# Giving the last expert pair of each layer sixteen weight homes instead of twelve

A Trainium2 kernel in raw Bass, reviewed for correctness before it was run.

## The reference

~~~python
import math
import jax
import jax.numpy as jnp
from jax import lax
import numpy as np
D_MODEL = 2048
BATCH = 1
SEQ = 256
DEPTH = 2
MIX_WIDTH = D_MODEL
SWA_WIDTH = MIX_WIDTH // 2
DN_WIDTH = MIX_WIDTH - SWA_WIDTH
HEAD_DIM = 64
N_Q_HEADS = SWA_WIDTH // HEAD_DIM
KV_GROUP = 8
N_KV_HEADS = N_Q_HEADS // KV_GROUP
WINDOW = 128
BLOCK = 128
ROPE_THETA = 10000.0
DN_HEAD_DIM = 128
DN_HEADS = DN_WIDTH // DN_HEAD_DIM
CONV_WIDTH = 4
CHUNK = 64
N_EXPERTS = 16
N_GROUPS = 4
EXPERTS_PER_GROUP = N_EXPERTS // N_GROUPS
TOP_K = 2
D_EXPERT = D_MODEL // 4
ALPHA = (2 * DEPTH) ** 0.25
BETA_INIT = (8 * DEPTH) ** -0.25
LN_EPS = 1e-5
RMS_EPS = 1e-6
SWA_KV_DIM = N_KV_HEADS * HEAD_DIM
DN_QKV_DIM = 3 * DN_WIDTH
PROJ_SIZES = (SWA_WIDTH, SWA_KV_DIM, SWA_KV_DIM, DN_QKV_DIM, DN_WIDTH, DN_HEADS, DN_HEADS)
PROJ_DIM = sum(PROJ_SIZES)
kernel_name = "hymba_swa_sink_gdn_grouped_moe_deepnorm"
def layer_norm(x, g, b):
    xf = x.astype(jnp.float32)
    mu = jnp.mean(xf, axis=-1, keepdims=True)
    xc = xf - mu
    var = jnp.mean(xc * xc, axis=-1, keepdims=True)
    return (xc * lax.rsqrt(var + LN_EPS) * g.astype(jnp.float32) + b.astype(jnp.float32)).astype(x.dtype)
def rope_tables(positions):
    inv_freq = 1.0 / (ROPE_THETA ** (jnp.arange(0, HEAD_DIM, 2, dtype=jnp.float32) / HEAD_DIM))
    ang = positions.astype(jnp.float32)[..., None] * inv_freq
    return jnp.cos(ang), jnp.sin(ang)
def apply_rope(x, cos, sin):
    xf = x.astype(jnp.float32)
    x1, x2 = jnp.split(xf, 2, axis=-1)
    c = cos[:, :, None, :]
    s = sin[:, :, None, :]
    return jnp.concatenate([x1 * c - x2 * s, x2 * c + x1 * s], axis=-1).astype(x.dtype)
def sliding_window_attention(q, k, v, sinks):
    B, S = q.shape[0], q.shape[1]
    nb = S // BLOCK
    qb = q.reshape(B, nb, BLOCK, N_KV_HEADS, KV_GROUP, HEAD_DIM)
    pad = ((0, 0), (BLOCK, 0), (0, 0), (0, 0))
    kp = jnp.pad(k, pad).reshape(B, nb + 1, BLOCK, N_KV_HEADS, HEAD_DIM)
    vp = jnp.pad(v, pad).reshape(B, nb + 1, BLOCK, N_KV_HEADS, HEAD_DIM)
    kb = jnp.concatenate([kp[:, :-1], kp[:, 1:]], axis=2)
    vb = jnp.concatenate([vp[:, :-1], vp[:, 1:]], axis=2)
    s = jnp.einsum('bnqhgd,bnkhd->bnhgqk', qb, kb).astype(jnp.float32) * (HEAD_DIM ** -0.5)
    qpos = jnp.arange(BLOCK)[:, None] + BLOCK
    kpos = jnp.arange(2 * BLOCK)[None, :]
    rel = qpos - kpos
    band = (rel >= 0) & (rel < WINDOW)
    not_pad = (jnp.arange(nb)[:, None, None] > 0) | (kpos >= BLOCK)[None]
    valid = band[None] & not_pad
    s = jnp.where(valid[None, :, None, None], s, -jnp.inf)
    sink = jnp.broadcast_to(
        sinks.astype(jnp.float32).reshape(N_KV_HEADS, KV_GROUP)[None, None, :, :, None, None],
        s.shape[:-1] + (1,))
    p = jax.nn.softmax(jnp.concatenate([s, sink], axis=-1), axis=-1)[..., :-1]
    o = jnp.einsum('bnhgqk,bnkhd->bnqhgd', p.astype(v.dtype), vb)
    return o.reshape(B, S, N_Q_HEADS * HEAD_DIM)
def causal_depthwise_conv(x, w):
    C = x.shape[-1]
    return lax.conv_general_dilated(
        x, w[:, None, :].astype(x.dtype), window_strides=(1,),
        padding=[(CONV_WIDTH - 1, 0)], dimension_numbers=('NWC', 'WIO', 'NWC'),
        feature_group_count=C)
def l2norm(x):
    return x * lax.rsqrt(jnp.sum(x * x, axis=-1, keepdims=True) + RMS_EPS)
def gated_delta_rule(q, k, v, g, beta):
    B, S, H, DK = q.shape
    DV = v.shape[-1]
    n = S // CHUNK
    def chunk(t):
        return t.reshape(B, n, CHUNK, H, -1).transpose(0, 3, 1, 2, 4)
    q, k, v = chunk(q), chunk(k), chunk(v)
    g = g.reshape(B, n, CHUNK, H).transpose(0, 3, 1, 2)
    beta = beta.reshape(B, n, CHUNK, H).transpose(0, 3, 1, 2)
    gc = jnp.cumsum(g, axis=-1)
    idx = jnp.arange(CHUNK)
    causal = idx[:, None] >= idx[None, :]
    strict = idx[:, None] > idx[None, :]
    decay = jnp.exp(jnp.where(causal, gc[..., :, None] - gc[..., None, :], -jnp.inf))
    kb = k * beta[..., None]
    vb = v * beta[..., None]
    L = jnp.where(strict, jnp.einsum('bhncd,bhnsd->bhncs', kb, k) * decay, 0.0)
    eye = jnp.eye(CHUNK, dtype=L.dtype)
    T = lax.linalg.triangular_solve(eye + L, jnp.broadcast_to(eye, L.shape),
                                    left_side=True, lower=True, unit_diagonal=True)
    u = jnp.einsum('bhncs,bhnsv->bhncv', T, vb)
    w = jnp.einsum('bhncs,bhnsk->bhnck', T, kb * jnp.exp(gc)[..., None])
    a_qk = jnp.where(causal, jnp.einsum('bhncd,bhnsd->bhncs', q, k) * decay, 0.0)
    qg = q * jnp.exp(gc)[..., None]
    kd = k * jnp.exp(gc[..., -1:] - gc)[..., None]
    glast = jnp.exp(gc[..., -1])
    xs = tuple(jnp.moveaxis(t, 2, 0) for t in (u, w, a_qk, qg, kd, glast))
    def step(state, inp):
        u_i, w_i, a_i, qg_i, kd_i, gl_i = inp
        v_new = u_i - jnp.einsum('bhck,bhkv->bhcv', w_i, state)
        o_i = jnp.einsum('bhck,bhkv->bhcv', qg_i, state) + jnp.einsum('bhcs,bhsv->bhcv', a_i, v_new)
        state = state * gl_i[..., None, None] + jnp.einsum('bhck,bhcv->bhkv', kd_i, v_new)
        return state, o_i
    s0 = jnp.zeros((B, H, DK, DV), jnp.float32)
    _, o = lax.scan(step, s0, xs)
    return o.transpose(1, 0, 3, 2, 4).reshape(B, S, H, DV)
def hybrid_mixer(h, w_in, sinks, conv_w, a_log, dt_bias, dn_norm_w, w_out, cos, sin):
    B, S, _ = h.shape
    proj = h @ w_in
    cuts = []
    off = 0
    for size in PROJ_SIZES[:-1]:
        off += size
        cuts.append(off)
    sq, sk, sv, dn_qkv, dn_z, dn_a, dn_b = jnp.split(proj, cuts, axis=-1)
    sq = apply_rope(sq.reshape(B, S, N_Q_HEADS, HEAD_DIM), cos, sin)
    sk = apply_rope(sk.reshape(B, S, N_KV_HEADS, HEAD_DIM), cos, sin)
    sv = sv.reshape(B, S, N_KV_HEADS, HEAD_DIM)
    attn_out = sliding_window_attention(sq, sk, sv, sinks)
    dn_qkv = jax.nn.silu(causal_depthwise_conv(dn_qkv, conv_w)).astype(jnp.float32)
    dq, dk, dv = jnp.split(dn_qkv, 3, axis=-1)
    dq = l2norm(dq.reshape(B, S, DN_HEADS, DN_HEAD_DIM)) * (DN_HEAD_DIM ** -0.5)
    dk = l2norm(dk.reshape(B, S, DN_HEADS, DN_HEAD_DIM))
    dv = dv.reshape(B, S, DN_HEADS, DN_HEAD_DIM)
    beta = jax.nn.sigmoid(dn_b.astype(jnp.float32))
    g = -jnp.exp(a_log.astype(jnp.float32)) * jax.nn.softplus(
        dn_a.astype(jnp.float32) + dt_bias.astype(jnp.float32))
    o = gated_delta_rule(dq, dk, dv, g, beta)
    z = dn_z.reshape(B, S, DN_HEADS, DN_HEAD_DIM).astype(jnp.float32)
    o = (o * lax.rsqrt(jnp.mean(o * o, axis=-1, keepdims=True) + RMS_EPS)
         * dn_norm_w.astype(jnp.float32) * jax.nn.silu(z))
    dn_out = o.reshape(B, S, DN_WIDTH).astype(h.dtype)
    return jnp.concatenate([attn_out, dn_out], axis=-1) @ w_out
def grouped_moe(h, router_w, router_bias, w_gate, w_up, w_down):
    B, S, D = h.shape
    t = h.reshape(-1, D)
    scores = jax.nn.sigmoid((t @ router_w).astype(jnp.float32))
    sel = scores + router_bias.astype(jnp.float32)
    grp_top = lax.top_k(sel.reshape(-1, N_GROUPS, EXPERTS_PER_GROUP), 2)[0]
    gidx = jnp.argmax(jnp.sum(grp_top, axis=-1), axis=-1)
    in_group = (jnp.arange(N_EXPERTS) // EXPERTS_PER_GROUP)[None, :] == gidx[:, None]
    _, eidx = lax.top_k(jnp.where(in_group, sel, -jnp.inf), TOP_K)
    wsel = jnp.take_along_axis(scores, eidx, axis=-1)
    wsel = wsel / jnp.sum(wsel, axis=-1, keepdims=True)
    gates = jnp.sum(jax.nn.one_hot(eidx, N_EXPERTS, dtype=jnp.float32) * wsel[..., None], axis=1)
    a = jnp.einsum('td,edf->etf', t, w_gate)
    u = jnp.einsum('td,edf->etf', t, w_up)
    hidden = jax.nn.silu(a) * u * gates.T.astype(t.dtype)[..., None]
    out = jnp.einsum('etf,efd->td', hidden, w_down)
    return out.reshape(B, S, D)
def setup_inputs(seed: int = 0) -> dict:
    key = jax.random.key(seed)
    ks = jax.random.split(key, 20)
    f32 = jnp.float32
    def nrm(k, shape, scale):
        return jax.random.normal(k, shape, f32) * scale
    x = nrm(ks[0], (BATCH, SEQ, D_MODEL), 1.0)
    positions = jnp.broadcast_to(jnp.arange(SEQ, dtype=jnp.int32), (BATCH, SEQ))
    w_in = nrm(ks[1], (DEPTH, D_MODEL, PROJ_DIM), D_MODEL ** -0.5)
    attn_sinks = nrm(ks[2], (DEPTH, N_Q_HEADS), 0.5)
    conv_w = nrm(ks[3], (DEPTH, CONV_WIDTH, DN_QKV_DIM), CONV_WIDTH ** -0.5)
    a_log = jnp.log(jax.random.uniform(ks[4], (DEPTH, DN_HEADS), f32, 1.0, 16.0))
    dt = jnp.exp(jax.random.uniform(ks[5], (DEPTH, DN_HEADS), f32, math.log(1e-3), math.log(1e-1)))
    dt_bias = dt + jnp.log(-jnp.expm1(-dt))
    dn_norm_w = 1.0 + nrm(ks[6], (DEPTH, DN_HEAD_DIM), 0.02)
    w_out = nrm(ks[7], (DEPTH, MIX_WIDTH, D_MODEL), MIX_WIDTH ** -0.5 * BETA_INIT)
    ln1_g = 1.0 + nrm(ks[8], (DEPTH, D_MODEL), 0.02)
    ln1_b = nrm(ks[9], (DEPTH, D_MODEL), 0.02)
    router_w = nrm(ks[10], (D_MODEL, N_EXPERTS), D_MODEL ** -0.5)
    router_bias = nrm(ks[11], (N_EXPERTS,), 0.01)
    w_gate = nrm(ks[12], (DEPTH, N_EXPERTS, D_MODEL, D_EXPERT), D_MODEL ** -0.5)
    w_up = nrm(ks[13], (DEPTH, N_EXPERTS, D_MODEL, D_EXPERT), D_MODEL ** -0.5)
    w_down = nrm(ks[14], (DEPTH, N_EXPERTS, D_EXPERT, D_MODEL), D_EXPERT ** -0.5 * BETA_INIT)
    ln2_g = 1.0 + nrm(ks[15], (DEPTH, D_MODEL), 0.02)
    ln2_b = nrm(ks[16], (DEPTH, D_MODEL), 0.02)
    return {"x": x, "positions": positions, "w_in": w_in, "attn_sinks": attn_sinks,
            "conv_w": conv_w, "a_log": a_log, "dt_bias": dt_bias, "dn_norm_w": dn_norm_w,
            "w_out": w_out, "ln1_g": ln1_g, "ln1_b": ln1_b, "router_w": router_w,
            "router_bias": router_bias, "w_gate": w_gate, "w_up": w_up, "w_down": w_down,
            "ln2_g": ln2_g, "ln2_b": ln2_b}
def reference(x, positions, w_in, attn_sinks, conv_w, a_log, dt_bias, dn_norm_w, w_out,
              ln1_g, ln1_b, router_w, router_bias, w_gate, w_up, w_down, ln2_g, ln2_b):
    cos, sin = rope_tables(positions)
    for l in range(DEPTH):
        mix = hybrid_mixer(x, w_in[l], attn_sinks[l], conv_w[l], a_log[l], dt_bias[l],
                           dn_norm_w[l], w_out[l], cos, sin)
        x = layer_norm(ALPHA * x + mix, ln1_g[l], ln1_b[l])
        ffn = grouped_moe(x, router_w, router_bias, w_gate[l], w_up[l], w_down[l])
        x = layer_norm(ALPHA * x + ffn, ln2_g[l], ln2_b[l])
    return x
_drawn_inputs = setup_inputs
def setup_inputs(seed=0):
    import zlib
    import numpy as np
    out = dict(_drawn_inputs(seed))
    spreads = {}
    factors = {'attn_sinks': 4.108, 'dn_norm_w': 3.969}
    for name, (base, spread) in spreads.items():
        noise = np.random.default_rng([zlib.crc32(name.encode()), seed]).standard_normal(out[name].shape)
        drawn = base * np.exp(spread * noise) if base else spread * noise
        out[name] = jnp.asarray(drawn.astype(out[name].dtype))
    for name, factor in factors.items():
        out[name] = (out[name] * factor).astype(out[name].dtype)
    return out
~~~

## The kernel before

This version passed the check below.

Parts that the change does not touch are left out, as marked.

~~~python
import math
from contextlib import ExitStack
import numpy as np
import concourse.bass as bass
from concourse import mybir
F32 = mybir.dt.float32
F32R = mybir.dt.float32r
I32 = mybir.dt.int32
ACT = mybir.ActivationFunctionType
ALU = mybir.AluOpType
AX = mybir.AxisListType
P = 128
WINDOW = 128
HEAD_DIM = 64
ROPE_THETA = 10000.0
LN_EPS = 1e-5
RMS_EPS = 1e-6
N_GROUPS = 4
SLOTS = 64
RING = 4
SIN_LIMIT = 3.1415925
class Signal:
# ... lines 23 to 26 left out
class Steps:
    def __init__(self, eng, counted, turn):
        self.eng, self.counted, self.turn, self.n = eng, counted, turn, 0
    def do(self, ins):
        self.n += 1
        return ins.then_inc(self.counted.sem, 1)
    def sync(self):
        self.eng.wait_ge(self.counted.sem, self.counted.at(self.turn, self.n))
    def link(self, ins):
        self.do(ins)
# ... lines 37 to 45 left out
def trunk(nc, x_in, positions, w_in, attn_sinks, conv_w, a_log, dt_bias, dn_norm_w, w_out, ln1_g, ln1_b,
          router_w, router_bias, w_gate, w_up, w_down, ln2_g, ln2_b, out):
    depth, D, proj_dim = w_in.shape
    T = x_in.shape[1]
    NT = T // P
    KC = D // P
# ... lines 52 to 59 left out
    F = w_gate.shape[3]
    FC = F // P
    EPG = n_exp // N_GROUPS
    EXTRA = 2 * T // SLOTS
    TURNS = n_exp + EXTRA
    assert n_exp % 2 == 0 and EXTRA % 2 == 0
    ALPHA = float((2 * depth) ** 0.25)
    HALF = n_dn // 2
    PANEL = 512
    PIECE = 4 * PANEL
# ... lines 70 to 75 left out
    IN_PANELS = [("kv", off_kv), ("q", 0), ("q", PANEL)]
    IN_PANELS += [("dn", off_dn + which * dn_dim + half * PANEL) for half in range(2) for which in range(3)]
    IN_PANELS += [("z", off_z), ("z", off_z + PANEL)]
    N_IN = len(IN_PANELS)
    N_OUT = D // PANEL
    MIX_PIECES = 4 * (N_IN - 1 + N_OUT)
    FAST = [1, 2, 3, 4, 5, 6, 7, 8, 9, 10, 13]
    N_FAST = len(FAST)
    HW = PANEL // 2
    PLAIN = [i for i in range(N_IN + N_OUT) if i not in FAST]
    ORDER = [(i, j) for i in range(1, N_IN) for j in range(4)]
# ... lines 87 to 90 left out
    SCATTER_BANKS = [4, 5, 6, 7, 1, 3, 4, 1]
    GATHER_BANKS = [0, 1, 3, 0]
    DOWN_ORDER = [1, 2, 3, 0]
    PART_BANKS = [4, 7]
    POOL_FINAL = [(0, 1024, 1536), (0, 1536, 2048), (1, 1792, 2048)]
    DVE_FINAL = [(0, 0, 512), (0, 512, 1024), (1, 0, 512), (1, 512, 1024), (1, 1024, 1536), (1, 1536, 1792)]
    NORM_BANKS = [4, 6, 7, 5]
    XT_BANKS = [[0, 1, 2, 3, 4, 5, 6, 7], [0, 1, 6, 7, 2, 3, 0, 1]]
    PAIR_OF_BANKS = {0: (0, 4), 11: (2, 3), 12: (0, 1), 14: (2, 3)}
    FAST_BANKS = {1: (1, 2, 3, 6), 13: (2, 3, 0, 1)}
    FAST_BANKS.update({i: (0, 1, 2, 3) for i in range(2, 11)})
    PRODUCTS = [("P1", 0, 0), ("P2", 1, 0), ("P6", 1, 1), ("P5", 2, 0), ("P7", 2, 1), ("P4", 3, 1), ("P3", 3, 0)]
    FIRST_IN_BANK = ("P1", "P2", "P5", "P4")
    TURNED = list(range(3, 9))
    SWAPPED = ("P5", "P7", "P4", "P3")
    EXP_SLOTS = 12
    PAIR_PIECES = 24
    EXTRA_SLOTS, FIRST = 4, 5
    LEAD = EXP_SLOTS + EXTRA_SLOTS
    LEAD_SLOTS = list(range(1, 8)) + list(range(9, LEAD - 1)) + [0, 8, LEAD - 1]
    BIG_HOMES, BIG_PIECES = EXP_SLOTS // 2, PAIR_PIECES // 2
    LEAD_PAIRS = 6
    LEAD_PIECES = LEAD_PAIRS * PAIR_PIECES
    assert LEAD_PAIRS + 2 == n_exp // 2
    FIRST_ONCE = (11, 13, 14, 15, 7)
    LEAD_HOME = {g: LEAD + i for i, g in enumerate(FIRST_ONCE)}
# ... lines 117 to 123 left out
    LEAD_USES = [sum(home == s for home in LEAD_HOME.values()) for s in range(LEAD + FIRST)]
    assert all(uses <= 2 * LEAD_PAIRS for uses in LEAD_USES)
    PAIR_COUNTED = PAIR_PIECES - 2
    assert MIX_PIECES % RING == 0 and PAIR_PIECES == 2 * EXP_SLOTS
    MIX_USES = MIX_PIECES // RING
    GATHER_TURNS = ((0, 1), (2,), (3,), ())
    LEVELS = P.bit_length() - 1
    N_FLAGS = 3 * n_exp
    AB_AT, TAPS_AT, COLS_AT = T, T + 64, T + 64 + 12 * n_dn
    assert COLS_AT + 2 * depth * KC <= PANEL
    ctx = ExitStack()
    with ctx:
        def sb(name, shape, dt=F32):
            return ctx.enter_context(nc.sbuf_tensor(name, shape, dt))
        def signal(name, per):
            return Signal(ctx.enter_context(nc.semaphore(name)), per)
# ... lines 140 to 157 left out
        BLK = P // 2
# ... lines 159 to 305 left out
        bank = [ctx.enter_context(nc.psum_tensor(f"bank{i}", [P, PANEL], F32)) for i in range(8)]
        consts = signal("consts", 0)
        pool_steps = signal("pool_steps", 0)
        rout_loaded = signal("rout_loaded", 0)
        x_loaded = [signal(f"x_loaded{t}", 0) for t in range(NT)]
        pos_loaded = signal("pos_loaded", 0)
        rope_act = signal("rope_act", 0)
        rope_dve = signal("rope_dve", 0)
        rope_steps = signal("rope_steps", 0)
        affine_steps = signal("affine_steps", 2 * NT)
        ring_free = signal("ring_free", 0)
        landed = [signal(f"landed{i}", 0) for i in range(EXP_SLOTS)]
        mix_landed = [signal(f"mix_landed{i}", 16 * MIX_USES) for i in range(RING)]
        kv_landed = [signal(f"kv_landed{i}", 16) for i in range(4)]
        sums_ready = signal("sums_ready", 4)
        combined_ready = signal("combined_ready", 4 * 4 * N_FAST)
        combined_free = signal("combined_free", 4 * N_FAST)
        fast_done = signal("fast_done", 4 * N_FAST)
        fast_copied = signal("fast_copied", N_FAST)
        fast_read = signal("fast_read", 3 * N_FAST)
        extra_landed = [signal(f"extra_landed{i}", LEAD_USES[EXP_SLOTS + i]) for i in range(EXTRA_SLOTS)]
        first_landed = [signal(f"first_landed{i}", LEAD_USES[LEAD + i]) for i in range(FIRST)]
        layer_open = signal("layer_open", 4)
        layer_open_dve = signal("layer_open_dve", 4)
        small_loaded = signal("small_loaded", 96)
        taps_done = signal("taps_done", 1)
        ln1_loaded = signal("ln1_loaded", 32)
        affine_loaded = signal("affine_loaded", 32)
        xt_done = signal("xt_done", 16)
        xt_act = signal("xt_act", 10)
        xt_dve = signal("xt_dve", 6)
        router_step = signal("router_step", 4)
        PARTS_READY, FOLDED, GAMMA_READ, RAW_LOGITS = 1, 2, 3, 4
        proj_done = signal("proj_done", 2 * len(PLAIN))
        proj_read = signal("proj_read", 4)
        z_read = signal("z_read", 2)
        ab_part_done = signal("ab_part_done", 1)
        ab_part_read = signal("ab_part_read", 1)
        ab_done = signal("ab_done", 1)
# ... lines 345 to 432 left out
        hidt_read = signal("hidt_read", 1)
        down_done = signal("down_done", 4)
        hi_ready = signal("hi_ready", 4)
        y_ready = signal("y_ready", 4)
# ... lines 437 to 444 left out
        def done_at(l, i, t):
            return proj_done.at(l, 2 * PLAIN.index(i) + t + 1)
        def piece(n):
            return ring[:, n % RING, :].rearrange("p (k n) -> p k n", k=4)
        def quarter(n, row, col):
            v = ring[:, n % RING, :].rearrange("p (a e h n) -> p a e h n", a=2, e=2, h=2)
            return v[:, :, row, col, :]
        big_home = [region_bq[:, 2 * n * PIECE:2 * (n + 1) * PIECE] for n in range(2)]
        big_home += [ring[:, 2 * n:2 * n + 2, :].rearrange("p r n -> p (r n)") for n in range(3)] + [x_t[:, :]]
        exp_slot = [big_home[n // 2][:, n % 2 * PIECE:(n % 2 + 1) * PIECE] for n in range(EXP_SLOTS)]
        hot = bank[4][:, 0:EXTRA * N_FLAGS].rearrange("p (j i) -> p j i", j=EXTRA)
        hot_w = bank[7][:, 0:EXTRA * N_FLAGS].rearrange("p (j i) -> p j i", j=EXTRA)
        hot_e = sb("hot_e", [P, EXTRA, n_exp])
        lead_slot = exp_slot + [region_cd[:, n * PIECE:(n + 1) * PIECE] for n in range(2)] + [rot_slot[:, :]]
        lead_slot += [mixer_small[:, :]]
        lead_slot += [mix_acc[:, n * PIECE:(n + 1) * PIECE] for n in range(2)]
        lead_slot += [region_a[:, n * PIECE:(n + 1) * PIECE] for n in (1, 2, 0)]
        lead_landed = landed + extra_landed + first_landed
        def lead_home(g):
            return lead_slot[LEAD_HOME[g]], lead_landed[LEAD_HOME[g]]
        def lead_before(g):
            return [n for n in range(g) if LEAD_HOME[n] == LEAD_HOME[g]]
        block = ctx.enter_context(nc.Block())
        @block.gpsimd
        def _(pool):
            s = Steps(pool, pool_steps, 0)
            def select(ap, op, fill, base, pattern):
                s.link(pool.affine_select(out=ap, in_=ap, compare_op=op, fill=fill, base=base,
                                          pattern=pattern, channel_multiplier=1))
            s.do(pool.memset(ident[:, :], 0.0))
            s.do(pool.memset(pairs[:, :], 0))
            for i in range(2):
                s.do(pool.memset(extra_e[:, i:i + 1], n_exp - 2 + i))
            for i in range(HEAD_DIM // 2):
                f = np.float32(1.0) / np.power(np.float32(ROPE_THETA), np.float32(2 * i / HEAD_DIM))
                s.do(pool.memset(inv_freq[:, i:i + 1], float(f)))
            s.sync()
            select(ident[:, :], ALU.not_equal, 1.0, 0, [[-1, P]])
            pool.sem_inc(consts.sem, 1)
            s.do(pool.memset(ones[:, :], 1.0))
            s.do(pool.memset(tri[:, :], 0.0))
# ... lines 486 to 572 left out
        def _(sp):
# ... lines 574 to 585 left out
            sp.wait_ge(consts.sem, 1)
            def load(n, counted, src):
                if n >= RING:
                    sp.wait_ge(ring_free.sem, counted + (EXP_SLOTS + n + 1 - RING))
                elif l:
                    sp.wait_ge(ring_free.sem, counted + (n // 2 * 2 + 8))
                sp.dma_start(piece(n), src).then_inc(mix_landed[n % RING].sem, 16)
            def expert_piece(n, experts, home, by_column=False):
                le = experts[n % 2]
                if n < 16:
                    w = (w_gate_v, w_up_v)[n // 8]
                    src = w[bass.ds(le, 1), :, n % 8 // 2, :].rearrange("a p f -> (a p) f")
                else:
                    f = (n - 16) // 2
                    src = w_down_v[bass.ds(le, 1), :, f, :].rearrange("a p d -> (a p) d")
                dst, arrived = home
                if n >= 16 and by_column:
                    c = DOWN_ORDER[(n - 16) // 2]
                    src = w_down_v[bass.ds(le, 1), :, :, c * PANEL:(c + 1) * PANEL].rearrange("a p f d -> (a p) f d")
                    dst = dst.rearrange("p (f d) -> p f d", f=FC)
                sp.dma_start(dst, src).then_inc(arrived.sem, 16)
            def first_pair(counted, experts, l):
                for n in (19, 8):
                    sp.wait_ge(ring_free.sem, counted + (EXP_SLOTS + 52 - 55))
                    expert_piece(n, experts, lead_home(n))
                for n in range(3, 6):
                    sp.wait_ge(ring_free.sem, counted + (n + 7))
                    expert_piece(n, experts, lead_home(n))
                sp.wait_ge(proj_done.sem, done_at(l, N_IN + N_OUT - 1, 1))
                for n in (6, 11, 13):
                    expert_piece(n, experts, lead_home(n))
                sp.wait_ge(router_step.sem, router_step.at(l, GAMMA_READ))
                expert_piece(14, experts, lead_home(14))
                sp.wait_ge(logit_done.sem, logit_done.at(l, 2))
                for n in (9, 10, 20):
                    expert_piece(n, experts, lead_home(n))
                sp.wait_ge(ln_done.sem, ln_done.at(l, 8))
                for n in (7, 15):
                    expert_piece(n, experts, lead_home(n))
            def wait_user(user, counted, ended):
                user_pair, user_n = user // PAIR_PIECES, user % PAIR_PIECES
                if user_n < PAIR_COUNTED:
                    sp.wait_ge(ring_free.sem, counted + (EXP_SLOTS + user_pair * PAIR_COUNTED + user_n + 1))
                else:
                    sp.wait_ge(down_done.sem, ended * 4 + (user_pair + 1) * 4)
            def lead_piece(g, counted, ended, l):
                pair, n = g // PAIR_PIECES, g % PAIR_PIECES
                wait_user(lead_before(g)[-1], counted, ended)
                expert_piece(n, (l * n_exp + 2 * pair, l * n_exp + 2 * pair + 1), lead_home(g))
            def slot_pair(counted, ended, experts, by_column=False):
                for n in range(PAIR_PIECES):
                    before = n + EXP_SLOTS
                    if n >= EXP_SLOTS:
                        sp.wait_ge(ring_free.sem, counted + (n + 1))
                    elif before < PAIR_COUNTED:
                        sp.wait_ge(ring_free.sem, counted + (EXP_SLOTS - PAIR_COUNTED + before + 1))
                    else:
                        sp.wait_ge(down_done.sem, ended * 4 + 4)
                    expert_piece(n, experts, (exp_slot[n % EXP_SLOTS], landed[n % EXP_SLOTS]), by_column)
            for l in range(depth):
                pairs0 = sp.value_load(pairs[0:1, bass.ds(l, 1)], min_val=l * n_exp // 2,
                                       max_val=depth * TURNS // 2) if l else 0
                first = sp.snap(l * (MIX_PIECES - 1) + pairs0 * PAIR_COUNTED) if l else 0
                def row(a):
                    return a[bass.ds(l, 1)].rearrange("a n -> (a n)").partition_broadcast(P)
                if l:
                    sp.wait_ge(ring_free.sem, first + (EXP_SLOTS - 6))
                    for j in range(4):
                        load_kv(l, j)
                for n, (i, j) in enumerate(ORDER):
                    if i < N_IN:
                        c0 = IN_PANELS[i][1]
                        load(n, first, w_in_v[bass.ds(l, 1), :, 4 * j:4 * j + 4, c0:c0 + PANEL]
                             .rearrange("a p k n -> (a p) k n"))
                    else:
                        c0 = (i - N_IN) * PANEL
                        load(n, first, w_out_v[bass.ds(l, 1), :, 4 * j:4 * j + 4, c0:c0 + PANEL]
                             .rearrange("a p k n -> (a p) k n"))
                    if (i, j) == (1, 3):
                        sp.wait_ge(layer_open.sem, layer_open.at(l, 4))
                        sp.sem_inc(open_seen.sem, 1)
                        sp.dma_start(w_ab[:, :, :], w_in_v[bass.ds(l, 1), :, :, off_ab - 16:off_ab + 16]
                                     .rearrange("a p k n -> (a p) k n")).then_inc(small_loaded.sem, 16)
# ... lines 669 to 687 left out
                    if i == N_IN + 2:
                        if j == 0:
                            sp.wait_ge(o_ready.sem, o_ready.at(l, 2))
                        for m in ((0, 18), (1, 2), (12, 16), (17,))[j]:
                            expert_piece(m, (l * n_exp, l * n_exp + 1), lead_home(m))
                first_e = first + (MIX_PIECES - 1)
                first_pair(first_e, (l * n_exp, l * n_exp + 1), l)
                for g in range(LEAD + FIRST, LEAD_PIECES):
                    lead_piece(g, first_e, pairs0, l)
                counted = first_e + LEAD_PAIRS * PAIR_COUNTED
                for n in range(PAIR_PIECES):
                    if n >= EXP_SLOTS:
                        sp.wait_ge(ring_free.sem, counted + (n + 1))
                    else:
                        wait_user(lead_last[n], first_e, pairs0)
                    expert_piece(n, (l * n_exp + 2 * LEAD_PAIRS, l * n_exp + 2 * LEAD_PAIRS + 1),
                                 (exp_slot[n % EXP_SLOTS], landed[n % EXP_SLOTS]))
                sp.wait_ge(route_ready.sem, l + 1)
                sp.sem_inc(route_seen.sem, 1)
                more = sp.value_load(extra_n[0:1, bass.ds(l, 1)], min_val=0, max_val=EXTRA // 2)
                def listed(j):
                    return [l * n_exp + sp.value_load(extra_e[0:1, bass.ds(j * 2 + i, 1)], min_val=0, max_val=n_exp - 1)
                            for i in range(2)]
                with sp.If(more > 0):
                    with sp.Fori(0, more) as j:
                        slot_pair(first_e + (n_exp // 2 - 1 + j) * PAIR_COUNTED, pairs0 + (n_exp // 2 - 2 + j), listed(j))
                slot_pair(first_e + (n_exp // 2 - 1 + more) * PAIR_COUNTED, pairs0 + (n_exp // 2 - 2 + more),
                          listed(more), True)
                sp.wait_ge(down_done.sem, pairs0 * 4 + 8)
                sp.dma_start(ln_par[:, 0, :], row(ln2_g)).then_inc(affine_loaded.sem, 16)
                sp.dma_start(ln_par[:, 1, :], row(ln2_b)).then_inc(affine_loaded.sem, 16)
            def store(t, lo, hi):
                sp.dma_start(out[0, t * P:(t + 1) * P, lo:hi], x_nat[:, t, lo:hi]).then_inc(stored.sem, 16)
            sp.wait_ge(final_ready.sem, 2)
            store(0, 0, 1024)
            sp.wait_ge(final_added.sem, 2)
            store(0, 1024, 2048)
            sp.wait_ge(final_ready.sem, 4)
            store(1, 0, 1024)
            sp.wait_ge(final_ready.sem, 6)
            sp.wait_ge(final_added.sem, 3)
            store(1, 1024, 2048)
            sp.wait_ge(stored.sem, 16 * 4)
        @block.tensor
        def _(pe):
            pe.wait_ge(consts.sem, 1)
            def transposes(g, src, dst):
                for j in range(4):
                    last = pe.transpose(dst[:, j * P:(j + 1) * P], src(j), ident[:, :])
                return last
            def spin(b, n):
                for _ in range(n):
# ... lines 740 to 743 left out
            for l in range(depth):
                pairs0 = pairs1 if l else 0
                def arrived(n):
                    pe.wait_ge(mix_landed[n % RING].sem, mix_landed[n % RING].at(l, 16 * (n // RING + 1)))
# ... lines 748 to 754 left out
                def settle(m):
                    if owed[0]:
                        m.then_inc(ring_free.sem, owed[0])
                        owed[0] = 0
                def k_step(i, k, tiles=(0, 1)):
# ... lines 760 to 767 left out
                    if kind == "kv":
                        if kk == 0 and tiles[0] == 0:
                            pe.wait_ge(kv_landed[j].sem, kv_landed[j].at(l, 16))
                    elif kk == 0 and tiles[0] == 0:
                        arrived(ORDER.index((i, j)))
                    b = [bank[n] for n in PAIR_OF_BANKS[i]]
# ... lines 774 to 785 left out
                    if k == KC - 1:
                        m.then_inc(proj_done.sem, 1)
                        owed[0] += kind != "kv"
                    elif kk == 3 and kind != "kv":
                        m.then_inc(ring_free.sem, 1)
                def fast_unit(i, j, name):
                    f = FAST.index(i)
# ... lines 793 to 840 left out
                    if name == "P4":
                        mm.then_inc(combined_free.sem, 1)
                    elif j == 3 and name in ("P1", "P6", "P7", "P3"):
                        mm.then_inc(fast_done.sem, 1)
                        owed[0] += name == "P3"
                    elif name == "P3":
                        mm.then_inc(ring_free.sem, 1)
                def fast_panel(i, lo=0, hi=28):
                    names = [name for name, _, _ in PRODUCTS]
# ... lines 850 to 852 left out
                def last_panel():
                    i = N_IN + N_OUT - 1
                    pe.wait_ge(fast_copied.sem, fast_copied.at(l, N_FAST))
                    for t in range(NT):
                        if t:
                            pe.wait_ge(fast_read.sem, fast_read.at(l, 3 * N_FAST - 2))
                        for k in range(KC):
# ... lines 860 to 865 left out
                            if t == k == 0:
                                m.then_inc(ring_free.sem, owed[0])
                            if t == 1 and kk == 3 and j < 3:
                                m.then_inc(ring_free.sem, 1)
                        m.then_inc(proj_done.sem, 1)
                def panel(i, first=0, end=KC):
# ... lines 872 to 1024 left out
                for half in range(2):
# ... lines 1026 to 1074 left out
                    for lev in range(LEVELS - 1):
                        for t in range(NT):
                            if lev:
                                pe.wait_ge(inv_ready.sem, inverted(lev - 1, t))
                            pe.sem_inc(blocks_seen.sem, 1)
                            in_quarters(lambda h: bank[4 + 2 * t][:, off(h)],
                                        lambda h, rows: l_t[rows, t, h, rows],
# ... lines 1082 to 1086 left out
                        for t in range(NT):
                            pe.wait_ge(masked_ready.sem, masked_at(lev, t))
                            pe.sem_inc(blocks_seen.sem, 1)
                            in_quarters(lambda h: bank[5 + 2 * t][:, off(h)],
                                        lambda h, rows: invt_c[rows, t, h, :],
# ... lines 1092 to 1096 left out
                    for t in range(NT):
                        pe.wait_ge(inv_ready.sem, inverted(LEVELS - 2, t))
                        pe.sem_inc(blocks_seen.sem, 1)
                        for h in range(HALF):
                            m = pe.matmul(bank[4 + 2 * t][upper, off(h)], l_t[lower, t, h, upper],
# ... lines 1102 to 1104 left out
                    for t in range(NT):
                        pe.wait_ge(masked_ready.sem, masked_at(LEVELS - 1, t))
                        pe.sem_inc(blocks_seen.sem, 1)
                        for h in range(HALF):
                            m = pe.matmul(bank[5 + 2 * t][lower, off(h)], masked[upper, t, h, :],
# ... lines 1110 to 1128 left out
                    for h in range(HALF):
                        pe.matmul(bank[4][:, h * P:(h + 1) * P], inv_t[:, 1, h], v_beta[:, 1, h], start=True, stop=False)
                        m = pe.matmul(bank[4][:, h * P:(h + 1) * P], w_t(h), state(h), start=False, stop=True)
                    m.then_inc(v1_done.sem, 1)
                    for h in range(HALF):
# ... lines 1134 to 1189 left out
                pe.matmul(bank[5][:, 0:n_exp], tri_strict[:, :], member[:, 0, :], start=True, stop=True)
                pe.matmul(bank[5][:, n_exp:2 * n_exp], tri_strict[:, :], member[:, 1, :], start=True, stop=False)
                pe.matmul(bank[5][:, n_exp:2 * n_exp], ones[:, :], member[:, 0, :], start=False, stop=True)\
                    .then_inc(rank_done.sem, 1)
                pe.matmul(bank[7][:, 0:n_exp], ones[:, :], member[:, 0, :], start=True, stop=False)
                pe.matmul(bank[7][:, 0:n_exp], ones[:, :], member[:, 1, :], start=False, stop=True)\
                    .then_inc(rank_done.sem, 1)
                def gather(q, b, turn):
# ... lines 1198 to 1208 left out
                def scatter(i, pieces, frees=0):
                    for n in pieces:
# ... lines 1211 to 1213 left out
                        m = pe.matmul(bank[SCATTER_BANKS[n]][:, :], scat[:, t, :], y_hi[:, c * PANEL:(c + 1) * PANEL],
                                      start=True, stop=False)
                        if frees and n == pieces[0]:
                            m.then_inc(ring_free.sem, frees)
                        pe.matmul(bank[SCATTER_BANKS[n]][:, :], scat[:, t, :], y_lo[:, c * PANEL:(c + 1) * PANEL],
                                  start=False, stop=True).then_inc(scat_put.sem, 1)
                spin(6, 4)
                def residual(t, c):
                    return pe.matmul(bank[4 * t + c][:, :], ident[:, :], acc[:, t, c * PANEL:(c + 1) * PANEL],
                                     start=True, stop=False)
                def column_out(q, m):
                    c = DOWN_ORDER[m]
                    cols = slice(c * PANEL, (c + 1) * PANEL)
                    pe.wait_ge(y_ready.sem, (q + (l + 1)) * 4 + (m + 1))
                    for t in range(NT):
                        if t and m == 3:
                            residual(1, c)
                        hi = pe.matmul(bank[4 * t + c][:, :], scat[:, t, :], y_hi[:, cols], start=m < 3, stop=False)
                        if t == 0 and m < 2:
                            hi.then_inc(ring_free.sem, 2)
                        pe.matmul(bank[4 * t + c][:, :], scat[:, t, :], y_lo[:, cols], start=False, stop=True)\
                            .then_inc(scat_put.sem, 1)
                def down_by_column(q, here, weights):
                    for m, c in enumerate(DOWN_ORDER):
                        n = 16 + 2 * m
                        if m == 1:
                            pe.wait_ge(scat_ready.sem, q + (l + 2))
                            pe.wait_ge(scat_added.sem, scat_added.at(q + l, 8))
                            residual(0, DOWN_ORDER[3]).then_inc(ring_free.sem, 2)
                        here(n)
                        here(n + 1)
                        pe.wait_ge(scat_added.sem, scat_added.at(q + l, c + 1 if c else 7))
                        for f in range(FC):
                            if m == 3 and f == 2:
                                column_out(q, 2)
                            for e in range(2):
                                rows = slice(e * SLOTS, (e + 1) * SLOTS)
                                mm = pe.matmul(bank[4 + c][rows, :], hid_t[:, f, rows],
                                               weights(n + e)[:, f * PANEL:(f + 1) * PANEL],
                                               start=(f == 0), stop=(f == FC - 1))
                        mm.then_inc(down_done.sem, 1)
                        if m in (1, 2):
                            column_out(q, m - 1)
                    column_out(q, 3)
                def pair_turn(q, turn=LEAD_PAIRS, last=False):
                    first = turn == 0
                    uses = q * 2 if turn == LEAD_PAIRS else pairs0 * 2
                    if l or turn == LEAD_PAIRS:
                        uses = pe.snap(uses)
                    def weights(n):
                        if turn < LEAD_PAIRS:
                            return lead_home(turn * PAIR_PIECES + n)[0]
                        return exp_slot[n % EXP_SLOTS]
                    def here(n):
                        if turn == LEAD_PAIRS:
                            home = n % EXP_SLOTS
                            use = n // EXP_SLOTS + 1
                        else:
                            g = turn * PAIR_PIECES + n
                            home, use = LEAD_HOME[g], len(lead_before(g)) + 1
                        if home < EXP_SLOTS:
                            pe.wait_ge(landed[home].sem, (uses + use) * 16)
                        else:
                            pe.wait_ge(lead_landed[home].sem, lead_landed[home].at(l, use) * 16)
                    if not first:
                        pe.wait_ge(scat_ready.sem, q + (l + 1))
                        pe.wait_ge(scat_added.sem, scat_added.at(q + (l - 1), 8))
                    pe.wait_ge(pick2_ready.sem, q + (l + 1))
                    for w in range(2):
                        if w and not first:
                            pe.wait_ge(y_ready.sem, (q + (l + 1)) * 4)
                            scatter(q, range(2), frees=2)
                        for j in range(4):
                            n = 8 * w + 2 * j
                            if w == 0:
# ... lines 1289 to 1294 left out
                            for kk in range(4):
                                k = 4 * j + kk
                                for e in range(2):
# ... lines 1298 to 1302 left out
                                    if first and k == 0 and w == 1 and e == 0:
                                        m.then_inc(ring_free.sem, 2)
                            m.then_inc(*((ring_free.sem, 2) if j < 3 else (gateup_done.sem, 1)))
                    pe.wait_ge(scat_ready.sem, q + (l + 1))
                    for t in range(NT):
                        m = pe.transpose(bank[0][:, t * P:(t + 1) * P], pick2[:, t, :], ident[:, :])
                        if t == 0:
                            m.then_inc(ring_free.sem, 2)
                    for t in range(NT):
                        m = pe.matmul(bank[0][:, NT * P:NT * P + 2], pick2[:, t, :], gate_col[:, t, :],
                                      start=(t == 0), stop=(t == NT - 1))
                    if first:
                        m.then_inc(scat_put.sem, 8)
                    if first:
                        pe.wait_ge(y_ready.sem, (q + (l + 1)) * 4)
                    else:
                        scatter(q, range(2, 5))
                    pe.wait_ge(hid_ready.sem, q + 1)
                    if not first:
                        scatter(q, [5])
                    for f in range(FC):
                        m = pe.transpose(bank[2][:, f * P:(f + 1) * P], hid_n[:, f * P:(f + 1) * P], ident[:, :])
                    m.then_inc(hidt_done.sem, 1)
                    if not first:
                        scatter(q, [6, 7])
                    pe.wait_ge(hidt_read.sem, q + 1)
                    if last:
                        down_by_column(q, here, weights)
                        return
                    for f in range(FC):
                        n = 16 + 2 * f
                        here(n)
                        here(n + 1)
                        for c in DOWN_ORDER:
                            if f == 0:
                                pe.wait_ge(scat_added.sem, scat_added.at(q + l, c + 1 if c else 7))
                            for e in range(2):
                                rows = slice(e * SLOTS, (e + 1) * SLOTS)
                                m = pe.matmul(bank[4 + c][rows, :], hid_t[:, f, rows],
                                              weights(n + e)[:, c * PANEL:(c + 1) * PANEL],
                                              start=(f == 0), stop=(f == FC - 1))
                            if f == FC - 1:
                                m.then_inc(down_done.sem, 1)
                        if f < FC - 1:
                            m.then_inc(ring_free.sem, 2)
                    if turn == LEAD_PAIRS - 1:
                        pe.wait_ge(scat_added.sem, scat_added.at(q + l, 8))
                        for home in range(EXP_SLOTS):
                            pe.sem_inc(landed[home].sem, 16 * (2 * LEAD_PAIRS - LEAD_USES[home]))
                pair_turn(pairs0, turn=0)
                pe.wait_ge(moe_open.sem, l + 1)
                pairs1 = pe.value_load(pairs[0:1, bass.ds(l + 1, 1)], min_val=n_exp // 2, max_val=depth * TURNS // 2)
                last_pair = pe.value_load(last_pairs[0:1, bass.ds(l, 1)], min_val=n_exp // 2 - 1,
                                          max_val=depth * TURNS // 2)
                pair_turn(pe.snap(pairs0 + 1) if l else 1, turn=1)
                for turn in range(2, LEAD_PAIRS):
                    pair_turn(pe.snap(pairs0 + turn) if l else turn, turn=turn)
                with pe.Fori(pairs0 + LEAD_PAIRS, last_pair) as q:
                    pair_turn(pe.snap(q * 1))
                pair_turn(last_pair, last=True)
        @block.scalar
        def _(act):
# ... lines 1365 to 1379 left out
            for t in range(NT):
                act.wait_ge(x_loaded[t].sem, 16)
                act.sem_inc(layer_open.sem, 2)
                act.sem_inc(layer_open_dve.sem, 2)
                take_x(0, t)
            for l in range(depth):
# ... lines 1386 to 1555 left out
                pairs1 = act.value_load(pairs[0:1, bass.ds(l + 1, 1)], min_val=n_exp // 2, max_val=depth * TURNS // 2)
                def pair_turn(q, last, first=False):
                    if first:
                        act.wait_ge(route_ready.sem, l + 1)
# ... lines 1560 to 1570 left out
                    for n, c in enumerate(DOWN_ORDER):
                        act.wait_ge(down_done.sem, q * 4 + (n + 1))
                        act.activation(y_hi[:, c * PANEL:(c + 1) * PANEL], bank[4 + c][:, :], ACT.Copy,
                                       scale=slot_gate[:, 0:1]).then_inc(hi_ready.sem, 1)
# ... lines 1575 to 1607 left out
        def _(dve):
# ... lines 1609 to 1626 left out
            for l in range(depth):
# ... lines 1628 to 2189 left out
                last_of = dve.value_load(pair_n[0:1, 0:1], min_val=n_exp // 2 - 1, max_val=TURNS // 2 - 1)
                def add_scattered(i, pieces, begin=False):
                    for n in pieces:
                        t, c = n // 4, n % 4
# ... lines 2194 to 2204 left out
                def column_stats(m, tiles=(0, 1)):
                    for t in tiles:
# ... lines 2207 to 2210 left out
                        s.do(dve.bn_stats(stats[:, t, c, :], bank[4 * t + c][:, :]))
                def pair_turn(pair, q, first=False, second=False, last=False):
                    if not first:
                        add_scattered(q, range(2), begin=second)
# ... lines 2215 to 2296 left out
_INS = ["x", "positions", "w_in", "attn_sinks", "conv_w", "a_log", "dt_bias", "dn_norm_w", "w_out", "ln1_g",
        "ln1_b", "router_w", "router_bias", "w_gate", "w_up", "w_down", "ln2_g", "ln2_b"]
def kernel(**inputs):
# ... lines 2300 to 2305 left out
    for name in _INS:
        a = _np.ascontiguousarray(inputs[name])
        arrays[f"in_{name}_dram"] = a
        args.append(nc.dram_tensor(f"in_{name}_dram", a.shape, _mybir.dt.from_np(a.dtype), kind="ExternalInput").ap())
    shape = tuple(inputs["x"].shape)
    args.append(nc.dram_tensor("out_0_dram", shape, _mybir.dt.float32, kind="ExternalOutput").ap())
# ... lines 2312 to 2315 left out
~~~

## The change

The four extra weight buffers (two in `region_cd`, plus `rot_slot` and `mixer_small`) stand idle once the lead pairs are done. The change lets the layer's last pair use them for its first four pieces, so those loads can start as soon as the lead pieces release the buffers. The other twenty pieces rotate over the twelve ordinary homes through `last_home`. Landing counts are adjusted with one more use per extra home and a bump for the ordinary homes that are now filled only once.

~~~diff
--- before.py
+++ after.py
@@ -322,9 +322,9 @@
         combined_free = signal("combined_free", 4 * N_FAST)
         fast_done = signal("fast_done", 4 * N_FAST)
         fast_copied = signal("fast_copied", N_FAST)
         fast_read = signal("fast_read", 3 * N_FAST)
-        extra_landed = [signal(f"extra_landed{i}", LEAD_USES[EXP_SLOTS + i]) for i in range(EXTRA_SLOTS)]
+        extra_landed = [signal(f"extra_landed{i}", LEAD_USES[EXP_SLOTS + i] + 1) for i in range(EXTRA_SLOTS)]
         first_landed = [signal(f"first_landed{i}", LEAD_USES[LEAD + i]) for i in range(FIRST)]
         layer_open = signal("layer_open", 4)
         layer_open_dve = signal("layer_open_dve", 4)
         small_loaded = signal("small_loaded", 96)
@@ -459,8 +459,10 @@
         lead_slot += [mixer_small[:, :]]
         lead_slot += [mix_acc[:, n * PIECE:(n + 1) * PIECE] for n in range(2)]
         lead_slot += [region_a[:, n * PIECE:(n + 1) * PIECE] for n in (1, 2, 0)]
         lead_landed = landed + extra_landed + first_landed
+        def last_home(n):
+            return EXP_SLOTS + n if n < EXTRA_SLOTS else (n - EXTRA_SLOTS) % EXP_SLOTS
         def lead_home(g):
             return lead_slot[LEAD_HOME[g]], lead_landed[LEAD_HOME[g]]
         def lead_before(g):
             return [n for n in range(g) if LEAD_HOME[n] == LEAD_HOME[g]]
@@ -631,18 +633,18 @@
             def lead_piece(g, counted, ended, l):
                 pair, n = g // PAIR_PIECES, g % PAIR_PIECES
                 wait_user(lead_before(g)[-1], counted, ended)
                 expert_piece(n, (l * n_exp + 2 * pair, l * n_exp + 2 * pair + 1), lead_home(g))
-            def slot_pair(counted, ended, experts, by_column=False):
+            def slot_pair(counted, ended, experts):
                 for n in range(PAIR_PIECES):
                     before = n + EXP_SLOTS
                     if n >= EXP_SLOTS:
                         sp.wait_ge(ring_free.sem, counted + (n + 1))
                     elif before < PAIR_COUNTED:
                         sp.wait_ge(ring_free.sem, counted + (EXP_SLOTS - PAIR_COUNTED + before + 1))
                     else:
                         sp.wait_ge(down_done.sem, ended * 4 + 4)
-                    expert_piece(n, experts, (exp_slot[n % EXP_SLOTS], landed[n % EXP_SLOTS]), by_column)
+                    expert_piece(n, experts, (exp_slot[n % EXP_SLOTS], landed[n % EXP_SLOTS]))
             for l in range(depth):
                 pairs0 = sp.value_load(pairs[0:1, bass.ds(l, 1)], min_val=l * n_exp // 2,
                                        max_val=depth * TURNS // 2) if l else 0
                 first = sp.snap(l * (MIX_PIECES - 1) + pairs0 * PAIR_COUNTED) if l else 0
@@ -710,10 +712,20 @@
                             for i in range(2)]
                 with sp.If(more > 0):
                     with sp.Fori(0, more) as j:
                         slot_pair(first_e + (n_exp // 2 - 1 + j) * PAIR_COUNTED, pairs0 + (n_exp // 2 - 2 + j), listed(j))
-                slot_pair(first_e + (n_exp // 2 - 1 + more) * PAIR_COUNTED, pairs0 + (n_exp // 2 - 2 + more),
-                          listed(more), True)
+                counted, experts = first_e + (n_exp // 2 - 1 + more) * PAIR_COUNTED, listed(more)
+                for n in range(PAIR_PIECES):
+                    home = last_home(n)
+                    if n < EXTRA_SLOTS:
+                        wait_user(lead_last[home], first_e, pairs0)
+                    elif n >= LEAD:
+                        sp.wait_ge(ring_free.sem, counted + (n + 1))
+                    elif home + EXP_SLOTS < PAIR_COUNTED:
+                        sp.wait_ge(ring_free.sem, counted + (EXP_SLOTS - PAIR_COUNTED + home + EXP_SLOTS + 1))
+                    else:
+                        sp.wait_ge(down_done.sem, (pairs0 + (n_exp // 2 - 2 + more)) * 4 + 4)
+                    expert_piece(n, experts, (lead_slot[home], lead_landed[home]), True)
                 sp.wait_ge(down_done.sem, pairs0 * 4 + 8)
                 sp.dma_start(ln_par[:, 0, :], row(ln2_g)).then_inc(affine_loaded.sem, 16)
                 sp.dma_start(ln_par[:, 1, :], row(ln2_b)).then_inc(affine_loaded.sem, 16)
             def store(t, lo, hi):
@@ -1262,13 +1274,15 @@
                         uses = pe.snap(uses)
                     def weights(n):
                         if turn < LEAD_PAIRS:
                             return lead_home(turn * PAIR_PIECES + n)[0]
-                        return exp_slot[n % EXP_SLOTS]
+                        return lead_slot[last_home(n)] if last else exp_slot[n % EXP_SLOTS]
                     def here(n):
                         if turn == LEAD_PAIRS:
-                            home = n % EXP_SLOTS
-                            use = n // EXP_SLOTS + 1
+                            home = last_home(n) if last else n % EXP_SLOTS
+                            use = 1 + (n >= (LEAD if last else EXP_SLOTS))
+                            if home >= EXP_SLOTS:
+                                use = LEAD_USES[home] + 1
                         else:
                             g = turn * PAIR_PIECES + n
                             home, use = LEAD_HOME[g], len(lead_before(g)) + 1
                         if home < EXP_SLOTS:
@@ -1327,8 +1341,10 @@
                         scatter(q, [6, 7])
                     pe.wait_ge(hidt_read.sem, q + 1)
                     if last:
                         down_by_column(q, here, weights)
+                        for home in range(PAIR_PIECES - LEAD, EXP_SLOTS):
+                            pe.sem_inc(landed[home].sem, 16)
                         return
                     for f in range(FC):
                         n = 16 + 2 * f
                         here(n)
~~~

## The check

The check is the build for the chip, then a run in the instruction-level simulator with its race detector on. The run must end, and the outputs must be finite and agree with the reference within bounds. The ways it can end:

A. it passes
B. a data race: two accesses to the same memory (SBUF, PSUM or DRAM) that nothing orders, a PSUM bank conflict among them
C. a semaphore race: a wait that different increments can meet, or an increment or clear that is not ordered with a wait and can change what the wait sees
D. deadlock or hang: instructions wait on each other for ever, whether the build finds the cycle, the simulator stops, or the run times out
E. NaN or inf turns up in an output or on the way
F. wrong values: finite, but they differ from the reference by more than the check allows
G. a read of memory that was never written or still holds another tile's data, or an access out of bounds
H. the build refuses the kernel: no space, an operand or instruction that the hardware rules do not allow, or a check of the builder such as low-precision accumulation
I. the chip stops the program with an error

## The review, before the run

**New placement.** `last_home` sends pieces 0..3 to homes 12..15, pieces 4..15 to homes 0..11, and pieces 16..23 to homes 0..7. Before, pieces 12..23 sat in homes 0..11. The down weights 16..23 therefore move from homes 4..11 to homes 0..7.

**Loads inside the last pair.**
- Pieces 16..23 wait for `counted + (n + 1)`. `ring_free` carries an offset of 12, so this is n-11 releases of this pair. Piece 16 needs piece 4 gone, which is release 5, and piece 23 needs release 12. Both are right.
- For n = 4..13 the wait is `counted + home + 3`, which is release home+13 of the pair before. That is the piece which held the home.
- Homes 10 and 11 held uncounted pieces 22 and 23, and they wait on `down_done`. Safe.

**Landing counts.**
- Extra homes receive LEAD_USES+1 loads per layer. The signal's `per` and the `use` in `here` agree.
- Homes 0..7 land twice. Homes 8..11 land once and get 16 from PE after `down_by_column`, so `q * 2` still holds. PE has already waited for those single landings, so the bump cannot satisfy an earlier wait.

**Releases by PE in the last pair.** Gate and up give 16 by the `pick2` transposes. `residual(0, ...)` makes 18 after column m=0. `column_out(q, 0)` makes 20 after column m=1, and `column_out(q, 1)` makes 22 after column m=2. Pieces 22 and 23 are covered only by `down_done`. The counts are unchanged, but what each count frees has changed.

**Next layer's prefetch: least trust.** SP reaches layer 1 soon after issuing piece 23. The wait `down_done >= pairs0 * 4 + 8` concerns only the first two turns of layer 0. The prefetch waits are untouched:
- `elif l: sp.wait_ge(ring_free.sem, counted + (n // 2 * 2 + 8))`, with `counted = first`. `first` is the last pair's base plus 22, so first+8 is 22+8-12 = 18 releases of that pair, and first+10 is 20.
- `piece(0)` and `piece(1)` are `ring[:, 0]` and `ring[:, 1]`. By `big_home` and `exp_slot` these are homes 4 and 5. Before, they held pieces 16 and 17, so 18 releases was exact. Now they hold pieces 20 and 21, which need 22.
- `piece(2)` and `piece(3)` are homes 6 and 7, which now hold pieces 22 and 23. Those need the final `down_done`, yet the wait is for 20 releases.

At 18 releases PE has finished only column m=0. SP then issues layer 1's `w_in` load into `ring[:, 0]` while PE still has to read piece 20 there in column m=2. No semaphore orders that write after the read. SP has also not waited for piece 20's own landing, so the two DMA writes are unordered as well. The Trainium skill's "DMA: Bandwidth & Descriptors" page says only a completion semaphore orders dependent DMAs.

The kv prefetch waits for `first + (EXP_SLOTS - 6)`, which is 16 releases. Under the old placement that freed exactly homes 0..3 (`region_bq`), so kv very likely lives there. Those homes now hold pieces 16..19. The body of `load_kv` is not shown, but the ring case stands without it.

Depth is 2, so this path runs. In time the load lands during the down columns, so the overlap is real.

**Other points.**
- `lead_last` is now indexed by 12..15 and its definition is not shown. If it covers only twelve homes, the build raises an index error.
- The next writers of `rot_slot` and `mixer_small` appear to be layer 1's mixer, after the last pair's normalisation. The visible `w_ab` load waits for `layer_open`.
- No wait depends on a later step of its own chain, so a deadlock looks unlikely.
- Shapes: every lead home is one PIECE wide, and the by-column rearrangement applies only to n >= 16.
- Numerics are unchanged apart from overwritten weights, which would also give wrong values if the race went unreported.

Chances: A 4, B 85, C 2, D 1, E 1, F 2, G 1, H 4, I 0.

Forecast: B.

## The result

The version failed with a data race.

~~~text
RaceCondition: Single-core race (core 0)
WRITE(region_b) without proper synchronization with prior op WRITE(region_b) that updates landed1 to 256, but this WRITE only waited on landed1 >= 240. Both are SDMA packets (numbered per (queue, engine) ring, over the whole run, in the order their producers registered them): prior is packets on HWDGE queue of SP (qSPDynamicHW) engines 0,1,2,3,4,5,6,7,8,9,10,11,12,13,14,15 (#262 on engine 0); current is packets on HWDGE queue of SP (qSPDynamicHW) engines 0,1,2,3,4,5,6,7,8,9,10,11,12,13,14,15 (#271 on engine 0): same ring (engine 0), but no packet from #262 up to (not including) #271 carries DM [cut]
Prior Instruction I-1608 :  SP DMACopy out=[dt.float32@region_b_set+2048:[[8192, 128], [512, 4], [1, 512]], R64[SP_bcreg0_lo:SP_bcreg0_hi]] in=[dt.float32@in_w_down_dram_set:R[SP_tmp_1606][[2048, 512], [1, 1], [1, 512]], R64[SP_bcreg0_lo:SP_bcreg0_hi]] queue=qSPDynamicHW mode=Copy oob_is_err=True cce_op=AluOpType.bypass single_packet=False ant_dge_precooked=False  update:S[landed1]+=16
Current Instruction I-1666 :  SP DMACopy wait:S[ring_free]>=R[SP_tmp_1663] out=[dt.float32@region_b_set+2048:[[8192, 128], [256, 4], [1, 256]]] in=[dt.float32@in_w_in_dram_set+11043840:[[5392, 128], [690176, 4], [1, 256]]] queue=qSPDynamicHW mode=Copy oob_is_err=True cce_op=AluOpType.bypass single_packet=False ant_dge_precooked=True  update:S[kv_landed0]+=16
~~~

## The repair

A later version passed the same check. Against the failing version:

~~~diff
--- before.py
+++ after.py
@@ -455,19 +455,19 @@
         hot = bank[4][:, 0:EXTRA * N_FLAGS].rearrange("p (j i) -> p j i", j=EXTRA)
         hot_w = bank[7][:, 0:EXTRA * N_FLAGS].rearrange("p (j i) -> p j i", j=EXTRA)
         hot_e = sb("hot_e", [P, EXTRA, n_exp])
         lead_slot = exp_slot + [region_cd[:, n * PIECE:(n + 1) * PIECE] for n in range(2)] + [rot_slot[:, :]]
         lead_slot += [mixer_small[:, :]]
         lead_slot += [mix_acc[:, n * PIECE:(n + 1) * PIECE] for n in range(2)]
         lead_slot += [region_a[:, n * PIECE:(n + 1) * PIECE] for n in (1, 2, 0)]
         lead_landed = landed + extra_landed + first_landed
         def last_home(n):
-            return EXP_SLOTS + n if n < EXTRA_SLOTS else (n - EXTRA_SLOTS) % EXP_SLOTS
+            return EXP_SLOTS + n if n < EXTRA_SLOTS else n % EXP_SLOTS
         def lead_home(g):
             return lead_slot[LEAD_HOME[g]], lead_landed[LEAD_HOME[g]]
         def lead_before(g):
             return [n for n in range(g) if LEAD_HOME[n] == LEAD_HOME[g]]
         block = ctx.enter_context(nc.Block())
         @block.gpsimd
         def _(pool):
             s = Steps(pool, pool_steps, 0)
             def select(ap, op, fill, base, pattern):
@@ -1336,19 +1336,19 @@
                         scatter(q, [5])
                     for f in range(FC):
                         m = pe.transpose(bank[2][:, f * P:(f + 1) * P], hid_n[:, f * P:(f + 1) * P], ident[:, :])
                     m.then_inc(hidt_done.sem, 1)
                     if not first:
                         scatter(q, [6, 7])
                     pe.wait_ge(hidt_read.sem, q + 1)
                     if last:
                         down_by_column(q, here, weights)
-                        for home in range(PAIR_PIECES - LEAD, EXP_SLOTS):
+                        for home in range(EXTRA_SLOTS):
                             pe.sem_inc(landed[home].sem, 16)
                         return
                     for f in range(FC):
                         n = 16 + 2 * f
                         here(n)
                         here(n + 1)
                         for c in DOWN_ORDER:
                             if f == 0:
                                 pe.wait_ge(scat_added.sem, scat_added.at(q + l, c + 1 if c else 7))
~~~

## Which parts matter

Each of these was run through the same check:

- only the part of the repair at lines 464 to 464 (from `return EXP_SLOTS + n if n < EXTRA_SLOTS else (n - EXTRA_SLOTS) % EXP_S`) of the failing version: deadlocked ("DeadlockException: Deadlock detected! / simulate(): machine quiescent with 6 timeline(s) still parked — deadlock: /   core 0 I-12579: parked on SemWait { wait: SyncWait { sync_type: semaphore, id: 240, ant_name: Some("gather_done"), wait_mode: sem_ge_reg, wait_value: None, wait_reg: Some("Activation_tmp_12576") }, receive_overhead_ns: 8 }")
- only the part of the repair at lines 1345 to 1345 (from `for home in range(PAIR_PIECES - LEAD, EXP_SLOTS):`) of the failing version: failed with a data race, as before

## Why

**The fault.** The line `return EXP_SLOTS + n if n < EXTRA_SLOTS else (n - EXTRA_SLOTS) % EXP_SLOTS` shifts the last pair's pieces by four homes. Pieces 16..19, the weights of the first two down columns, move from homes 4..7 to homes 0..3. Pieces 20..23 move to homes 4..7. The next layer's prefetch waits still assume the old places.

**The two writes.**
- The prior instruction writes `w_down` at `region_b` offset 2048 and updates `landed1`. Offset 2048 is one PIECE, which is home 1. The pieces of the last pair in home 1 are 5 and 17, and only 17 is a `w_down` piece.
- The current instruction reads `w_in`, updates `kv_landed0` and writes from the same offset. It is layer 1's first kv load.

**Why the kv load may start early.** It waits for `first + (EXP_SLOTS - 6)`. For layer 1, `first` is the last pair's base plus 22. With the offset of 12, that wait is 22 + 6 - 12 = 16 releases of the last pair. PE gives the sixteenth at the `pick2` transposes, before any down column. In the version before, homes 0..3 held pieces 12..15 at that point, so 16 releases was exact.

**The numbers 240 and 256.** With eight pairs in layer 0, the last pair has q = 7 and `uses` = 14. PE's `here(5)` waits for (14 + 1) * 16 = 240. That wait precedes the sixteenth release, so SP inherits it through `ring_free`. Piece 17 raises the count to 256, and PE waits for that only in `here(17)`, after release 16. The kv load is therefore ordered after piece 5 and not after piece 17. Nothing orders it after PE's read of piece 17 either, though the message names only the two writes.

**The repair.** `n % EXP_SLOTS` puts pieces 12..15 back in homes 0..3 and pieces 16..23 back in homes 4..11. Sixteen releases again free homes 0..3. The ring prefetch waits of 18 and 20 releases again match pieces 16, 17 and 18, 19 in homes 4..7. This is a real cure, because the unchanged waits now cover the last users of those bytes. The run stopped at the kv load, so the ring overlap in the failing version was never reported.

The second repaired line carries the accounting. Homes 0..3 now land once in the last pair and homes 4..11 twice, so the bump must go to `range(EXTRA_SLOTS)`.

**What the part runs show.**
- With the bump alone changed, the race stays, because the placement is untouched.
- With the placement alone changed, the run deadlocks. By count, homes 0..3 end layer 0 one landing short, at 240 instead of 256. In layer 1, SP's load into such a home comes first and raises it to 256 at most. PE's wait in `here`, later in the chain, asks for 272 at that home's first use, if the home serves a lead piece. SP's next load into the home waits for PE to release the earlier piece, so PE never gets its count. The printed ScalarE wait on `gather_done` fits an engine held up behind PE. Only one of six parked timelines is printed, so the exact first blocker is not settled.

The placement line removes the race, and the bump line is needed so that the new placement does not hang.

**Not involved.** The `+ 1` on `extra_landed`, the SP wait branches and the `use` formula in `here` all survive the repair unchanged.

## On a chip

Yes by the code: the kv load may overwrite home 1 with `w_in` data before PE has read piece 17, which gives wrong down products, or a late piece 17 may land on the kv weights. The Trainium skill's "DMA: Bandwidth & Descriptors" page says that a shared queue does not order two DMAs and that the completion semaphore must be waited for. How often the overlap would corrupt data depends on timing that no run here shows.

## The review in hindsight

The forecast was right. The deciding step was to keep going after the last pair's own loads balanced and to ask what the untouched layer 1 waits assumed: "The counts are unchanged, but what each count frees has changed." Turning `first + (EXP_SLOTS - 6)` into 16 releases, and listing which pieces homes 0..3 now hold, gave the reported conflict. The review also saw that a load's own landing was not waited for, which is the form the message took.

The emphasis fell on the ring loads at 18 and 20 releases, with kv second. The kv loads come earlier in SP's code and wait for fewer releases, so they were the first to be reported. The review could not see `load_kv`, and its inference that kv lives in homes 0..3 was borne out by the reported load, which writes home 1.

The sentence "In time the load lands during the down columns, so the overlap is real" was asserted without timing. The missing order alone carried the case.

## What to carry to other kernels

When a change moves data among reused buffers, recheck every later writer of those buffers, including prefetches for the next layer that the diff does not touch. A wait on a running count of releases holds for a placement only if that count covers the last piece which the placement puts in the buffer, so work out which piece the awaited count frees and which piece the buffer now holds. When the number of loads per buffer changes, move the semaphore compensation with it: here the placement repair without its matching bump deadlocked.
